# A change to a kernel

A Trainium2 kernel in Tile. Each change is traced through the code before it is run; then its result is given, and at the end why.

## The inputs

From the reference program:

~~~python
D_MODEL = 4096
BATCH = 1
SEQ = 256
DEPTH = 1
CHUNK = 64
LEFT_CHUNKS = 8
BAND = LEFT_CHUNKS + 1
ATT_WIDTH = D_MODEL // 2
CONV_WIDTH = D_MODEL - ATT_WIDTH
N_HEADS = 16
HEAD_DIM = ATT_WIDTH // N_HEADS
MAX_REL = 256
CONV_K = 31
PLE_DIM = 256
EPS = 1e-6
NEG_INF = -1e30
IN_COLS = 4 * ATT_WIDTH + 3 * CONV_WIDTH
kernel_name = "hymba_chunked_attn_conformer_conv_block"
_drawn_inputs = setup_inputs
def setup_inputs(seed: int = 0) -> dict:
    key = jax.random.key(seed)
    ks = jax.random.split(key, 20)
    n = jax.random.normal
    f = jnp.float32
    return {
        "x": n(ks[0], (BATCH, SEQ, D_MODEL), f),
        "p": n(ks[1], (DEPTH, BATCH, SEQ, PLE_DIM), f),
        "norm_in_g": 1.0 + 0.05 * n(ks[2], (DEPTH, D_MODEL), f),
        "w_in": n(ks[3], (DEPTH, D_MODEL, IN_COLS), f) * D_MODEL ** -0.5,
        "rel_table": 0.1 * n(ks[4], (DEPTH, N_HEADS, 2 * MAX_REL + 1), f),
        "w_dw": n(ks[5], (DEPTH, CONV_K, CONV_WIDTH), f) * CONV_K ** -0.5,
        "b_dw": 0.02 * n(ks[6], (DEPTH, CONV_WIDTH), f),
        "conv_ln_g": 1.0 + 0.05 * n(ks[7], (DEPTH, CONV_WIDTH), f),
        "conv_ln_b": 0.02 * n(ks[8], (DEPTH, CONV_WIDTH), f),
        "w_pw": n(ks[9], (DEPTH, CONV_WIDTH, CONV_WIDTH), f) * CONV_WIDTH ** -0.5,
        "b_pw": 0.02 * n(ks[10], (DEPTH, CONV_WIDTH), f),
        "attn_out_g": 1.0 + 0.05 * n(ks[11], (DEPTH, ATT_WIDTH), f),
        "conv_out_g": 1.0 + 0.05 * n(ks[12], (DEPTH, CONV_WIDTH), f),
        "w_out": n(ks[13], (DEPTH, D_MODEL, D_MODEL), f) * D_MODEL ** -0.5,
        "ple_norm_g": 1.0 + 0.05 * n(ks[14], (DEPTH, D_MODEL), f),
        "w_ple_gate": n(ks[15], (DEPTH, D_MODEL, D_MODEL), f) * D_MODEL ** -0.5,
        "b_ple_gate": 0.02 * n(ks[16], (DEPTH, D_MODEL), f),
        "w_ple": n(ks[17], (DEPTH, PLE_DIM, D_MODEL), f) * PLE_DIM ** -0.5,
        "final_g": 1.0 + 0.05 * n(ks[18], (D_MODEL,), f),
    }
def setup_inputs(seed=0):
    import zlib
    import numpy as np
    out = dict(_drawn_inputs(seed))
    spreads = {}
    factors = {'b_dw': 3.814,
     'conv_ln_g': 2.827,
     'conv_ln_b': 8.0,
     'b_pw': 5.087,
     'attn_out_g': 3.434,
     'conv_out_g': 3.451,
     'ple_norm_g': 27.21,
     'b_ple_gate': 64.0}
    for name, (base, spread) in spreads.items():
        noise = np.random.default_rng([zlib.crc32(name.encode()), seed]).standard_normal(out[name].shape)
        drawn = base * np.exp(spread * noise) if base else spread * noise
        out[name] = __import__('jax').numpy.asarray(drawn.astype(out[name].dtype))
    for name, factor in factors.items():
        out[name] = (out[name] * factor).astype(out[name].dtype)
    return out
~~~

## The kernel

This version passes the check below. Parts that the changes do not touch are left out, as marked.

~~~python
from collections import deque
from contextlib import ExitStack
from functools import partial
import concourse.bass as bass
import concourse.tile as tile
from concourse import mybir
from concourse.masks import make_identity
from concourse._compat import with_exitstack
F32 = mybir.dt.float32
F32R = mybir.dt.float32r
AF = mybir.ActivationFunctionType
ALU = mybir.AluOpType
AX = mybir.AxisListType
P = 128
NB = 512
KC = 2
FIRST = 2
WARM = 5
EPS = 1e-6
NEG = -1e30
@with_exitstack
def hybrid_block(
# ... lines 23 to 44 left out
):
    nc = tc.nc
    _, T, D = x.shape
    NH = T // P
    AW = attn_out_g.shape[1]
    CW = conv_out_g.shape[1]
    H = rel_table.shape[1]
    HD = AW // H
    TAPS = w_dw.shape[1]
    PAD = TAPS - 1
    PLE = p.shape[3]
    KD = D // P
    KCW = CW // P
    GH = NB // HD
    MAXR = (rel_table.shape[2] - 1) // 2
    assert HD == P and NH == 2
    cpool = ctx.enter_context(tc.tile_pool(name="cpool", bufs=1))
    big = ctx.enter_context(tc.tile_pool(name="big", bufs=12))
    act = ctx.enter_context(tc.tile_pool(name="act", bufs=8))
    wpool = ctx.enter_context(tc.tile_pool(name="wpool", bufs=5))
    ps_acc = ctx.enter_context(tc.tile_pool(name="ps_acc", bufs=4, space=bass.MemoryType.PSUM))
    ps_tmp = ctx.enter_context(tc.tile_pool(name="ps_tmp", bufs=4, space=bass.MemoryType.PSUM))
    first_scratch = ExitStack()
    spool = first_scratch.enter_context(tc.tile_pool(name="spool", bufs=2))
    def tmp_psum():
        return ps_tmp.tile([P, 512], F32, tag="tmp", name="tmp_ps")
    pin = tc.keep_in_program_order
    gin_rows = spool.tile([KD, P], F32, name="gin_rows", bufs=1)
    nc.sync.dma_start(gin_rows, norm_in_g[0].rearrange("(k q) -> k q", q=P))
    o_q, o_k, o_v, o_za = 0, AW, 2 * AW, 3 * AW
    o_a, o_g, o_zc = 4 * AW, 4 * AW + CW, 4 * AW + 2 * CW
    w_in0 = w_in[0]
    x_first = act.tile([P, NH, NB], F32, tag="act", name="xin")
    w_first = []
    for k in range(FIRST):
        t = wpool.tile([P, KC, NB], F32, tag="w", name="wt")
# ... lines 81 to 86 left out
    idle = spool.tile([P, NB], mybir.dt.bfloat16, name="idle", bufs=1)
    nc.vector.memset(idle, 0.0)
    idle_out = cpool.tile([P, 1], F32, name="idle_out")
    pin(nc.scalar.activation(idle_out, idle[:, :1], AF.Identity))
    idle_ps = tmp_psum()
    for _ in range(WARM):
        pin(nc.tensor.matmul(idle_ps, idle[:, :P], idle, start=True, stop=True))
    ident = cpool.tile([P, P], F32, name="ident")
    make_identity(nc, ident)
    mean_w = spool.tile([P, P], F32, name="mean_w", bufs=1)
    nc.gpsimd.memset(mean_w, 1.0 / CW)
    ones = spool.tile([P, P], F32, name="ones", bufs=1)
    nc.gpsimd.memset(ones, 1.0)
    mhalf = cpool.tile([P, NH], F32, name="mhalf")
    nc.gpsimd.memset(mhalf, -0.5)
    def rsqrt(dst, src, n):
        nc.vector.tensor_scalar(dst, src, 1.0 / n, EPS, ALU.mult, ALU.add)
        nc.gpsimd.tensor_tensor(dst, dst, mhalf[:, : dst.shape[1]], ALU.pow)
    gin_ps = tmp_psum()
    nc.tensor.transpose(gin_ps[:, :KD], gin_rows, ident[:KD, :KD])
    g_in = cpool.tile([P, KD], F32, name="g_in")
    pin(nc.vector.tensor_copy(g_in, gin_ps[:, :KD]))
    def big_tile():
        return big.tile([P, 4, 2, T], F32R, tag="big", name="big_t")
    def split_from_psum(dst, i, src, scale):
        hi, lo = dst[:, i, 0, :], dst[:, i, 1, :]
        return (
            nc.scalar.activation(hi, src, AF.Identity, scale=scale),
            nc.vector.scalar_tensor_tensor(
                lo, src, scale, hi.bitcast(F32), ALU.mult, ALU.subtract
            ),
        )
    def transposed(src, blocks, then=lambda ins: None):
        pt = tmp_psum()
        for i, b in enumerate(blocks):
            for h in range(NH):
                then(
                    nc.tensor.transpose(
                        pt[:, i * T + h * P : i * T + (h + 1) * P],
                        src[:, h, b * P : (b + 1) * P],
                        ident,
                    )
                )
        return [pt[:, i * T : (i + 1) * T] for i in range(len(blocks))]
    def transposed_split(src, dst, g, col0, **kw):
        for pair in range(2):
            blocks = (2 * pair, 2 * pair + 1)
            for b, pt in zip(blocks, transposed(src, blocks, **kw)):
                split_from_psum(dst, b, pt, g[:, col0 + b : col0 + b + 1])
    later = deque()
    def fill(n):
        for _ in range(min(n, len(later))):
            later.popleft()()
    def weight_parts(w, col, k0, kc, tiles=None):
        wt = wpool.tile([P, KC, NB], F32, tag="w", name="wt")
        nc.sync.dma_start(
            wt[:, :kc, :],
            w[k0 * P : (k0 + kc) * P, col : col + NB].rearrange("(k q) n -> q k n", q=P),
        )
        return parts_of(wt, kc, tiles)[0]
    def part_tiles():
        return [wpool.tile([P, KC, NB], F32R, tag=tag, name=tag, bufs=3) for tag in ("wh", "wl")]
    def parts_of(wt, kc, tiles=None):
        if tiles is None:
            tiles = part_tiles()
        wh, wl = tiles
        made = (
            nc.scalar.copy(wh[:, :kc, :], wt[:, :kc, :]),
            nc.vector.tensor_tensor(
                wl[:, :kc, :], wt[:, :kc, :], wh[:, :kc, :].bitcast(F32), ALU.subtract
            ),
        )
        return (wh, wl), made
    def accumulate(acc, h, lhs, kb, wh, wl, k, kblocks, kinds=range(3)):
        t, i = lhs[kb // 4], kb % 4
        xh = t[:, i, 0, h * P : (h + 1) * P]
        xl = t[:, i, 1, h * P : (h + 1) * P]
        for kind in kinds:
            a, b = ((xh, wh), (xl, wh), (xh, wl))[kind]
            nc.tensor.matmul(
                acc, a, b[:, k, :],
                start=kb == 0 and kind == 0, stop=kb == kblocks - 1 and kind == 2,
            )
    def product(w, col, lhs, kblocks, pool=None, tag="acc", ahead=None, lag=(), given=()):
        acc = [
            (pool or ps_acc).tile([P, NB], F32, tag=tag, name=f"acc{h}") for h in range(NH)
        ]
        starts = list(range(len(given))) + list(range(len(given), kblocks, KC))
        kept = starts[len(starts) - len(lag) :] if lag else []
        held = []
        for k0 in starts:
            kc = 1 if k0 < len(given) else min(KC, kblocks - k0)
            if k0 < len(given):
                wh, wl = given[k0]
                for kind in range(3):
                    for h in range(NH):
                        accumulate(acc[h], h, lhs, k0, wh, wl, 0, kblocks, (kind,))
                continue
            keep = k0 in kept
            wh, wl = weight_parts(w, col, k0, kc, lag[kept.index(k0)] if keep else None)
            if keep:
                held.append((k0, kc, wh, wl))
            for k in range(kc):
                for h in range(1 if keep else NH):
                    accumulate(acc[h], h, lhs, k0 + k, wh, wl, k, kblocks)
                if ahead and given and k0 + k == len(given):
                    ahead(k0)
            if ahead:
                ahead(k0 + kc)
            fill(2)
        def rest():
            for k0, kc, wh, wl in held:
                for k in range(kc):
                    accumulate(acc[1], 1, lhs, k0 + k, wh, wl, k, kblocks)
        return (acc, rest) if lag else acc
    def combine(dst, at, pts, g):
        s = spool.tile([P, NB], F32, tag="row", name="s_comb", bufs=3)
        a = spool.tile([P, NB], F32, tag="row", name="a_comb", bufs=3)
        nc.scalar.activation(a[:, :T], pts[0], AF.Identity, scale=g[:, :1])
        a00, a10 = a[:, :P], a[:, P:T]
        s3, s5, s2, s4 = (s[:, i * P : (i + 1) * P] for i in range(4))
        stt = nc.vector.scalar_tensor_tensor
        nc.vector.tensor_tensor(s3, a00, a10, ALU.subtract)
        stt(s5, pts[1][:, P:], g[:, 1:2], a10, ALU.mult, ALU.subtract)
        stt(s2, s5, -1.0, a00, ALU.mult, ALU.subtract)
        stt(s4, pts[1][:, :P], g[:, 1:2], s2, ALU.mult, ALU.add)
        hi, lo = dst[:, at : at + 2, 0, :], dst[:, at : at + 2, 1, :]
        src = s.rearrange("q (i t) -> q i t", t=T)
        nc.scalar.copy(hi, src)
        nc.vector.tensor_tensor(lo, src, hi.bitcast(F32), ALU.subtract)
    def pair_parts(src):
        tiles = [spool.tile([P, 2, NB], F32R, tag=tag, name=tag, bufs=2) for tag in ("uh", "ul")]
        return parts_of(src, 2, tiles)[0]
    def mixed_product(w, col, lhs, comb, order, after=None):
        c = [[ps_acc.tile([P, NB], F32, tag="acc", name=f"acc{h}{j}") for j in range(2)] for h in range(NH)]
        helper = {}
        begun, ends = set(), {}
        for n, (_, seven) in enumerate(order):
            for name in ("P1", "P5", "P6", "P7", "P2", "P3", "P4") if seven else ("P2", "P3", "P4", "X"):
                ends[name] = n
        banks = {"P2": c[0][0], "P3": c[0][1], "P4": c[1][0], "X": c[1][1]}
        made = []
        def add(name, x, w2, n, final):
            for kind, (a, b) in enumerate(((x[0], w2[0]), (x[1], w2[0]), (x[0], w2[1]))):
                made.append(
                    nc.tensor.matmul(
                        banks[name], a, b, start=name not in begun,
                        stop=final and ends[name] == n and kind == 2,
                    )
                )
                begun.add(name)
        def block(kb, h):
            t = lhs[kb // 4]
            return [t[:, kb % 4, q, h * P : (h + 1) * P] for q in range(2)]
        for n, (pair, seven) in enumerate(order):
            wts = []
            for k in range(2):
                wt = wpool.tile([P, 2, NB], F32, tag="w", name="wt")
                kb = 2 * pair + k
                nc.sync.dma_start(
                    wt,
                    w[kb * P : (kb + 1) * P, col : col + 2 * NB].rearrange("q (j n) -> q j n", n=NB),
                )
                wts.append(wt)
            if not seven:
                for k in range(2):
                    wh, wl = parts_of(wts[k], 2)[0]
                    for j in range(2):
                        for h in range(NH):
                            name = (("P2", "P3"), ("P4", "X"))[h][j]
                            add(name, block(2 * pair + k, h), (wh[:, j], wl[:, j]), n, k == 1)
                continue
            if not helper:
                for name in ("P1", "P5", "P7", "P6"):
                    helper[name] = ps_tmp.tile([P, NB], F32, tag="tmp", name=f"acc_{name}")
                banks.update(helper)
            w0, w1 = wts
            ua = spool.tile([P, 2, NB], F32, tag="u", name="ua")
            ub = spool.tile([P, 2, NB], F32, tag="u", name="ub")
            plus = partial(nc.vector.tensor_tensor, op=ALU.add)
            w0h, w0l = parts_of(w0, 1)[0]
            plus(ua[:, 0], w0[:, 0], w0[:, 1])
# ... lines 269 to 273 left out
            ubh, ubl = pair_parts(ub)
            first = len(made)
            def s_of(i):
                t, at = comb(pair)
                return [t[:, at + i // 2, q, (i % 2) * P : (i % 2 + 1) * P] for q in range(2)]
            k0, k1 = 2 * pair, 2 * pair + 1
            add("P1", block(k0, 0), (w0h[:, 0], w0l[:, 0]), n, True)
            add("P5", s_of(1), (uah[:, 0], ual[:, 0]), n, True)
            add("P7", s_of(0), (uah[:, 1], ual[:, 1]), n, True)
            add("P2", block(k1, 0), (w1h[:, 0], w1l[:, 0]), n, True)
            add("P3", s_of(3), (w1h[:, 1], w1l[:, 1]), n, True)
            add("P6", s_of(2), (ubh[:, 0], ubl[:, 0]), n, True)
            add("P4", block(k1, 1), (ubh[:, 1], ubl[:, 1]), n, True)
            if after is not None and len(begun) and first >= 0 and not getattr(add, "tied", False):
                tc.add_manual_dep(
                    made[first].ins, after.ins.name,
                    mybir.DependencyInfo(mybir.DependencyClass.NoSync, mybir.DependencyReason.DATA),
                    reason="transposes before helpers",
                )
                add.tied = True
        return c, helper
    def square_sum(dst, src):
        junk = spool.tile([P, NB], mybir.dt.bfloat16, tag="junk", name="junk")
        nc.scalar.activation(junk, src, AF.Square, accum_out=dst)
    def rstd_of(partial, n, name):
        r = cpool.tile([P, partial.shape[1]], F32, name=name)
        nc.vector.tensor_reduce(r, partial, AX.X, ALU.add)
        rsqrt(r, r, n)
        return r
    ssq_x = cpool.tile([P, NH, D // NB], F32, name="ssq_x")
    xT = []
    squares = [[partial(square_sum, ssq_x[:, h, :1], x_first[:, h, :]) for h in range(NH)]]
    def load_x(c):
        xin = act.tile([P, NH, NB], F32, tag="act", name="xin")
        loaded = nc.sync.dma_start(
            xin, x[0, :, c * NB : (c + 1) * NB].rearrange("(h q) n -> q h n", q=P)
        )
        xT.append(big_tile())
        if c == 1:
            pin(loaded)
            transposed_split(xin, xT[-1], g_in, 4 * c, then=pin)
        else:
            transposed_split(xin, xT[-1], g_in, 4 * c)
        squares.append(
            [partial(square_sum, ssq_x[:, h, c : c + 1], xin[:, h, :]) for h in range(NH)]
        )
        while len(squares) > (0 if c == D // NB - 1 else 2):
            later.extend(squares.pop(0))
    def first_operands():
        given = []
        xT.append(big_tile())
        for blocks in ((0,), (1,), (2, 3)):
# ... lines 326 to 335 left out
    rows = [(conv_ln_g, KCW), (conv_ln_b, KCW), (b_dw, KCW), (attn_out_g, AW // P),
            (conv_out_g, KCW), (ple_norm_g, KD)]
    n_rows = sum(n for _, n in rows)
    at = [sum(n for _, n in rows[:i]) for i in range(len(rows))]
    prm_rows = spool.tile([n_rows, P], F32, name="prm_rows", bufs=1)
    DWC = 4
    DWR = TAPS * KCW // DWC
    dw_rows = spool.tile([DWR, DWC, P], F32, tag="stage", name="dw_rows")
    def load_parameters():
        for (src, n), r0 in zip(rows, at):
            nc.sync.dma_start(prm_rows[r0 : r0 + n, :], src[0].rearrange("(k q) -> k q", q=P))
        taps = w_dw[0].rearrange("t (b j q) -> (t b) j q", j=DWC, q=P)
        for lo, hi in ((0, DWR // 32 * 32), (DWR // 32 * 32, DWR)):
            nc.sync.dma_start(dw_rows[lo:hi], taps[lo:hi])
    def load_ahead(kb):
        if kb == KD // 2:
            load_parameters()
        if kb % 4 == 2 and kb // 4 + 1 < D // NB:
            load_x(kb // 4 + 1)
    given, made = first_operands()
# ... lines 356 to 358 left out
    r_x = rstd_of(ssq_x, D, "r_x")
    prm_ps = tmp_psum()
    nc.tensor.transpose(prm_ps[:, :n_rows], prm_rows, ident[:n_rows, :n_rows])
    prm = cpool.tile([P, n_rows], F32, name="prm")
    nc.vector.tensor_copy(prm, prm_ps[:, :n_rows])
    ln_g, ln_b, bdw, ga, gc, gp = (prm[:, a : a + n] for a, (_, n) in zip(at, rows))
    dw = spool.tile([P, KCW, TAPS], F32, name="dw", bufs=1)
# ... lines 366 to 375 left out
    def conv_tap(cv, uT, i, b, k):
        if k == 0:
            nc.vector.tensor_scalar(
                cv[:, i, :], uT[:, i, :T], dw[:, b, 0:1], bdw[:, b : b + 1], ALU.mult, ALU.add
            )
        else:
            nc.vector.scalar_tensor_tensor(
                cv[:, i, :], uT[:, i, k : k + T], dw[:, b, k : k + 1], cv[:, i, :],
                ALU.mult, ALU.add,
            )
    def glu_conv(c):
        accg = product(w_in0, o_g + c * NB, xT, KD) if c else gate_0
        sg = spool.tile([P, NH, NB], F32, tag="stage", name="sg")
# ... lines 389 to 391 left out
        uT = spool.tile([P, 4, PAD + T], F32, tag="hd", name="uT", bufs=5)
# ... lines 393 to 397 left out
        for pair in range(2):
# ... lines 399 to 410 left out
        cv = act.tile([P, 4, T], F32, tag="act", name="cv")
# ... lines 412 to 416 left out
    def layer_norm_swish():
        add = nc.gpsimd.tensor_tensor
        st = {}
        def hd_tile(name):
            return spool.tile([P, 4, T], F32, tag="hd", name=name, bufs=5)
        def fold(s):
            add(s[:, :2, :], s[:, :2, :], s[:, 2:, :], ALU.add)
            add(s[:, 0, :], s[:, 0, :], s[:, 1, :], ALU.add)
            return s[:, 0, :]
        def stat(key, m):
            st[key] = cpool.tile([P, T], F32, tag="ln_stat", name=key)
            nc.scalar.copy(st[key], m)
        def mean(s):
            m = tmp_psum()
            nc.tensor.matmul(m[:, :T], mean_w, fold(s), start=True, stop=True)
            stat("mu", m[:, :T])
        def total(c):
            if c == 0:
                st["s"] = hd_tile("lnsum")
                add(st["s"], conv[0], conv[1], ALU.add)
            elif c > 1:
                add(st["s"], st["s"], conv[c], ALU.add)
        def center(c, i):
            cv = conv[c]
            nc.vector.tensor_tensor(cv[:, i, :], cv[:, i, :], st["mu"], ALU.subtract)
        def square(c):
            s = hd_tile("sq")
            nc.scalar.activation(s, conv[c], AF.Square)
            if c == 0:
                st["q"] = s
            else:
                add(st["q"], st["q"], s, ALU.add)
        def variance(s):
            s = fold(s)
            m = tmp_psum()
            for h in range(NH):
                nc.tensor.matmul(
                    m[:, h : h + 1], s[:, h * P : (h + 1) * P], mean_w[:, :1],
                    start=True, stop=True,
                )
            st["r"] = cpool.tile([P, NH], F32, name="r_ln")
            rsqrt(st["r"], m[:, :NH], 1)
        def spread(s):
            m = tmp_psum()
            for h in range(NH):
                d = s[:, 0, h * P : (h + 1) * P]
                nc.vector.tensor_scalar(d, ident, st["r"][:, h : h + 1], None, ALU.mult)
                nc.tensor.matmul(m[:, h * P : (h + 1) * P], ones, d, start=True, stop=True)
            stat("rs", m[:, :T])
        def swish(c, i):
            cv, b = conv[c], 4 * c + i
            nc.vector.tensor_tensor(cv[:, i, :], cv[:, i, :], st["rs"], ALU.mult)
            nc.scalar.activation(
                cv[:, i, :], cv[:, i, :], AF.Silu,
                scale=ln_g[:, b : b + 1], bias=ln_b[:, b : b + 1],
            )
        def split(c, i):
            if i == 0:
                uS.append(big_tile())
            hi, lo = uS[c][:, i, 0, :], uS[c][:, i, 1, :]
            nc.scalar.copy(hi, conv[c][:, i, :])
            nc.vector.tensor_tensor(lo, conv[c][:, i, :], hi.bitcast(F32), ALU.subtract)
        n = len(conv)
        rest = [lambda: None] * 4
        later.extend(partial(total, c) for c in range(n))
# ... lines 482 to 494 left out
    y_a = []
    ssq_a = cpool.tile([P, NH, AW // NB], F32, name="ssq_a")
    def to_heads(acc, name):
        st = spool.tile([P, NH, NB], F32, tag="stage", name="st")
        for h in range(NH):
            nc.scalar.activation(st[:, h, :], acc[h], AF.Identity, scale=r_x[:, h : h + 1])
        t = spool.tile([P, GH, T], F32, tag="hd", name=name, bufs=5)
        for pair in range(GH // 2):
# ... lines 503 to 515 left out
    def attention(g, qT, kT, v, bias):
        y = act.tile([P, NH, NB], F32, tag="act", name="y_a")
        for hd in range(GH):
# ... lines 519 to 521 left out
            s = spool.tile([P, P + T], F32, tag="s", name="s")
            nm = spool.tile([P, NH], F32, tag="nm", name="nm")
            den = spool.tile([P, NH], F32, tag="den", name="den")
# ... lines 525 to 539 left out
            pT = spool.tile([P, 3 * P], F32, tag="pT", name="pT")
# ... lines 541 to 553 left out
    def heads(g):
        bias = spool.tile([P, GH, T], F32, tag="hd", name="bias", bufs=5)
# ... lines 556 to 568 left out
        v = spool.tile([P, NH, NB], F32, tag="hd", name="v", bufs=5)
# ... lines 570 to 575 left out
    for g in range(n_g):
        if g + 1 < n_g:
            glu_conv(g + 1)
        else:
            layer_norm_swish()
        heads(g)
    r_a = rstd_of(ssq_a, AW, "r_a")
    def broadcast_row(src, n0, n):
        t = spool.tile([P, n], F32, tag="row", name="row", bufs=3)
        nc.sync.dma_start(
            t, bass.AP(tensor=src.tensor, offset=src.offset + n0, ap=[[0, P], [1, n]])
        )
        return t
    fill(len(later))
    first_scratch.close()
    spool = ctx.enter_context(tc.tile_pool(name="lpool", bufs=2))
    y_c = []
    ssq_c = cpool.tile([P, NH, CW // NB], F32, name="ssq_c")
    for c in range(CW // NB):
        row = broadcast_row(b_pw, c * NB, NB)
        acc = product(w_pw[0], c * NB, uS, KCW)
        y = act.tile([P, NH, NB], F32, tag="act", name="y_c")
        for h in range(NH):
            nc.vector.tensor_tensor(y[:, h, :], acc[h], row, ALU.add)
            square_sum(ssq_c[:, h, c : c + 1], y[:, h, :])
        y_c.append(y)
    r_c = rstd_of(ssq_c, CW, "r_c")
    def gated(y, col, r_y):
        acc = product(w_in0, col, xT, KD)
        sz = spool.tile([P, NH, NB], F32, tag="stage", name="sz")
        for h in range(NH):
            nc.scalar.activation(sz[:, h, :], acc[h], AF.Silu, scale=r_x[:, h : h + 1])
            nc.vector.scalar_tensor_tensor(
                y[:, h, :], y[:, h, :], r_y[:, h : h + 1], sz[:, h, :], ALU.mult, ALU.mult
            )
    def to_operand(y, g, c):
        yT.append(big_tile())
        transposed_split(y, yT[-1], g, 4 * c)
    yT = []
    for c, y in enumerate(y_a):
        gated(y, o_za + c * NB, r_a)
        to_operand(y, ga, c)
    for c, y in enumerate(y_c):
        gated(y, o_zc + c * NB, r_c)
    for c, y in enumerate(y_c):
        to_operand(y, gc, c)
    hs, hT, hS = [], [], []
    last_transpose = []
    def hT_last(ins):
        last_transpose[:] = [ins]
    ssq_h = cpool.tile([P, NH, D // NB], F32, name="ssq_h")
    for c in range(D // NB):
        hc = act.tile([P, NH, NB], F32, tag="act", name="hc")
        nc.sync.dma_start(
            hc, x[0, :, c * NB : (c + 1) * NB].rearrange("(h q) n -> q h n", q=P)
        )
        acc = product(w_out[0], c * NB, yT, KD)
        for h in range(NH):
            nc.vector.tensor_tensor(hc[:, h, :], acc[h], hc[:, h, :], ALU.add)
            square_sum(ssq_h[:, h, c : c + 1], hc[:, h, :])
        t = big_tile()
        if c % 2 == 0:
            hS.append(big_tile())
        for pair in range(2):
            blocks = (2 * pair, 2 * pair + 1)
            pts = transposed(hc, blocks, then=hT_last)
            for b, pt in zip(blocks, pts):
                split_from_psum(t, b, pt, gp[:, 4 * c + b : 4 * c + b + 1])
            if pair == 0 and c < D // NB - 1:
                combine(hS[c // 2], 2 * (c % 2), pts, gp[:, 4 * c : 4 * c + 2])
        hs.append(hc)
        hT.append(t)
    r_h = rstd_of(ssq_h, D, "r_h")
    pin = spool.tile([P, NH, PLE], F32, tag="stage", name="pin")
    nc.sync.dma_start(pin, p[0, 0].rearrange("(h q) n -> q h n", q=P))
    pT = spool.tile([P, PLE // P, 2, T], F32R, tag="pT_in", name="pT_in", bufs=1)
    ppt = tmp_psum()
    for b in range(PLE // P):
        for h in range(NH):
            nc.tensor.transpose(
                ppt[:, b * T + h * P : b * T + (h + 1) * P], pin[:, h, b * P : (b + 1) * P], ident
            )
        split_from_psum(pT, b, ppt[:, b * T : (b + 1) * T], 1.0)
    n_f = D // NB
    ssq_f = cpool.tile([P, NH, n_f], F32, name="ssq_f")
    def add_gated(c, h, acc, pacc, row, fg):
        hc, gt = hs[c][:, h, :], gts[h]
        nc.vector.scalar_tensor_tensor(gt, acc, r_h[:, h : h + 1], row, ALU.mult, ALU.add)
        nc.scalar.activation(gt, gt, AF.Sigmoid)
        nc.vector.tensor_tensor(gt, pacc, gt, ALU.mult)
        last = c == n_f - 1
        (nc.vector if last else nc.gpsimd).tensor_tensor(hc, hc, gt, ALU.add)
        square_sum(ssq_f[:, h, c : c + 1], hc)
        if not last:
            nc.gpsimd.tensor_tensor(hc, hc, fg, ALU.mult)
    def finish(h, fg):
        r = rstd_of(ssq_f[:, h : h + 1, :], D, f"r_f{h}")
        for c in range(n_f - 1, -1, -1):
            hc = hs[c][:, h, :]
            if c == n_f - 1:
                nc.vector.scalar_tensor_tensor(hc, hc, r, fg, ALU.mult, ALU.mult)
            elif c % 2:
                nc.vector.tensor_scalar(hc, hc, r, None, ALU.mult)
            else:
                nc.scalar.activation(hc, hc, AF.Identity, scale=r)
            nc.sync.dma_start(out[0, h * P : (h + 1) * P, c * NB : (c + 1) * NB], hc)
    def add_gated_pair(c0, c, helper):
        rows = [broadcast_row(b_ple_gate, (c0 + j) * NB, NB) for j in range(2)]
        z = [spool.tile([P, 2, NB], F32, tag="stage", name="z") for _ in range(2)]
        tt, stt = nc.vector.tensor_tensor, nc.vector.scalar_tensor_tensor
        r = [r_h[:, h : h + 1] for h in range(NH)]
        z00, z01, z10, z11 = z[0][:, 0], z[0][:, 1], z[1][:, 0], z[1][:, 1]
        nc.scalar.copy(z10, helper["P1"])
        stt(z00, helper["P1"], r[0], rows[0], ALU.mult, ALU.add)
        tt(z10, helper["P6"], z10, ALU.add)
        tt(z01, helper["P5"], z10, ALU.add)
        stt(z01, z01, r[0], rows[1], ALU.mult, ALU.subtract)
        tt(z10, helper["P7"], z10, ALU.add)
        tt(z11, helper["P5"], z10, ALU.add)
        stt(z10, z10, r[1], rows[0], ALU.mult, ALU.add)
        stt(z11, z11, r[1], rows[1], ALU.mult, ALU.subtract)
        pacc = [
            product(w_ple[0], (c0 + j) * NB, [pT], PLE // P, pool=ps_tmp, tag="tmp")
            for j in range(2)
        ]
        for j in range(2):
            fg = broadcast_row(final_g, (c0 + j) * NB, NB)
            for h in range(NH):
                gt, hc = z[h][:, j], hs[c0 + j][:, h, :]
                stt(gt, c[h][j], r[h], gt, ALU.mult, ALU.subtract if j else ALU.add)
                nc.scalar.activation(gt, gt, AF.Sigmoid)
                tt(gt, pacc[j][h], gt, ALU.mult)
                tt(hc, hc, gt, ALU.add)
                square_sum(ssq_f[:, h, c0 + j : c0 + j + 1], hc)
                tt(hc, hc, fg, ALU.mult)
    def units(text):
        return [(int(u.rstrip("*")), u.endswith("*")) for u in text.split()]
    first_order = units("1 3 5 7 0* 9 2* 4* 11 6* 13 8* 10* 15 12* 14")
    order = units("1 0* 3 2* 5 4* 7 6* 9 8* 11 10* 13 12* 15 14")
    for c0 in range(0, n_f - 2, 2):
        add_gated_pair(
            c0,
            *mixed_product(
                w_ple_gate[0], c0 * NB, hT, lambda pair: (hS[pair // 4], pair % 4),
                order if c0 else first_order, None if c0 else last_transpose[0],
            ),
        )
    for c in range(n_f - 2, n_f):
        row = broadcast_row(b_ple_gate, c * NB, NB)
        fg = broadcast_row(final_g, c * NB, NB)
        pacc = product(w_ple[0], c * NB, [pT], PLE // P, pool=ps_tmp, tag="tmp")
        gt = spool.tile([P, NH, NB], F32, tag="stage", name="gt")
        gts = [gt[:, h, :] for h in range(NH)]
        if c < n_f - 1:
            acc = product(w_ple_gate[0], c * NB, hT, KD)
            for h in range(NH):
                add_gated(c, h, acc[h], pacc[h], row, fg)
        else:
            keep = [big_tile().rearrange("q a b t -> q (a b t)") for _ in range(4)]
            lag = [
                [t[:, i * KC * NB : (i + 1) * KC * NB].rearrange("q (k n) -> q k n", n=NB) for i in range(2)]
                for t in keep
            ] + [None] * 3
            acc, rest = product(w_ple_gate[0], c * NB, hT, KD, lag=lag)
            add_gated(c, 0, acc[0], pacc[0], row, fg)
            rest()
            finish(0, fg)
            add_gated(c, 1, acc[1], pacc[1], row, fg)
            finish(1, fg)
_INS = ['x', 'p', 'norm_in_g', 'w_in', 'rel_table', 'w_dw', 'b_dw', 'conv_ln_g', 'conv_ln_b',
        'w_pw', 'b_pw', 'attn_out_g', 'conv_out_g', 'w_out', 'ple_norm_g', 'w_ple_gate',
        'b_ple_gate', 'w_ple', 'final_g']
_OUTS = [((1, 256, 4096), 'float32')]
def kernel(**inputs):
# ... lines 750 to 756 left out
    for name in _INS:
        a = _np.ascontiguousarray(inputs[name])
        arrays[f"in_{name}_dram"] = a
        args.append(nc.dram_tensor(f"in_{name}_dram", a.shape, _mybir.dt.from_np(a.dtype), kind="ExternalInput").ap())
    for i, (shape, dtype) in enumerate(_OUTS):
        dt = _mybir.dt.from_np(_np.dtype(dtype))
        args.append(nc.dram_tensor(f"out_{i}_dram", shape, dt, kind="ExternalOutput").ap())
# ... lines 764 to 769 left out
~~~

## The check

Each version is built for the chip and then run in the instruction-level simulator with its race detector on. The run must end, and the outputs must be finite and agree with the reference within bounds. A version can fail by a data race, a semaphore race, a deadlock, NaN or inf, wrong values, a read of memory that it has not written, or a refusal by the build. The simulator fills memory that was never written with NaN and refuses most reads of bytes that still belong to an earlier tile. Tile gives a tile its slot at its first write; tiles of one tag take their slots in the order in which the code first writes them, while other ready work may be reordered; a deadlock over slots is found when the kernel is built.

## Change 1, to the kernel above

~~~diff
--- before.py
+++ after.py
@@ -116,17 +116,19 @@
                 lo, src, scale, hi.bitcast(F32), ALU.mult, ALU.subtract
             ),
         )
+    last_transpose = []
     def transposed(src, blocks, then=lambda ins: None):
         pt = tmp_psum()
         for i, b in enumerate(blocks):
             for h in range(NH):
-                then(
+                last_transpose[:] = [
                     nc.tensor.transpose(
                         pt[:, i * T + h * P : i * T + (h + 1) * P],
                         src[:, h, b * P : (b + 1) * P],
                         ident,
                     )
-                )
+                ]
+                then(*last_transpose)
         return [pt[:, i * T : (i + 1) * T] for i in range(len(blocks))]
     def transposed_split(src, dst, g, col0, **kw):
         for pair in range(2):
@@ -167,7 +169,7 @@
                 acc, a, b[:, k, :],
                 start=kb == 0 and kind == 0, stop=kb == kblocks - 1 and kind == 2,
             )
-    def product(w, col, lhs, kblocks, pool=None, tag="acc", ahead=None, lag=(), given=()):
+    def product(w, col, lhs, kblocks, pool=None, tag="acc", ahead=None, lag=(), given=(), fills=2):
         acc = [
             (pool or ps_acc).tile([P, NB], F32, tag=tag, name=f"acc{h}") for h in range(NH)
         ]
@@ -193,31 +195,62 @@
                     ahead(k0)
             if ahead:
                 ahead(k0 + kc)
-            fill(2)
+            fill(fills)
         def rest():
             for k0, kc, wh, wl in held:
                 for k in range(kc):
                     accumulate(acc[1], 1, lhs, k0 + k, wh, wl, k, kblocks)
         return (acc, rest) if lag else acc
-    def combine(dst, at, pts, g):
+    def combined_parts(dst, at, a, a01, a11, g):
         s = spool.tile([P, NB], F32, tag="row", name="s_comb", bufs=3)
-        a = spool.tile([P, NB], F32, tag="row", name="a_comb", bufs=3)
-        nc.scalar.activation(a[:, :T], pts[0], AF.Identity, scale=g[:, :1])
-        a00, a10 = a[:, :P], a[:, P:T]
+        a00, a10 = a[:, :P], a[:, P:]
         s3, s5, s2, s4 = (s[:, i * P : (i + 1) * P] for i in range(4))
         stt = nc.vector.scalar_tensor_tensor
         nc.vector.tensor_tensor(s3, a00, a10, ALU.subtract)
-        stt(s5, pts[1][:, P:], g[:, 1:2], a10, ALU.mult, ALU.subtract)
+        stt(s5, a11, g, a10, ALU.mult, ALU.subtract)
         stt(s2, s5, -1.0, a00, ALU.mult, ALU.subtract)
-        stt(s4, pts[1][:, :P], g[:, 1:2], s2, ALU.mult, ALU.add)
+        stt(s4, a01, g, s2, ALU.mult, ALU.add)
         hi, lo = dst[:, at : at + 2, 0, :], dst[:, at : at + 2, 1, :]
         src = s.rearrange("q (i t) -> q i t", t=T)
         nc.scalar.copy(hi, src)
         nc.vector.tensor_tensor(lo, src, hi.bitcast(F32), ALU.subtract)
+    def combine(dst, at, pts, g):
+        a = spool.tile([P, NB], F32, tag="row", name="a_comb", bufs=3)
+        nc.scalar.activation(a[:, :T], pts[0], AF.Identity, scale=g[:, :1])
+        combined_parts(dst, at, a[:, :T], pts[1][:, :P], pts[1][:, P:], g[:, 1:2])
+    def combine_again(dst, at, t, i):
+        a = spool.tile([P, NB], F32, tag="row", name="a_comb", bufs=3)
+        nc.vector.tensor_tensor(
+            a.rearrange("q (i t) -> q i t", t=T), t[:, i : i + 2, 0, :].bitcast(F32),
+            t[:, i : i + 2, 1, :].bitcast(F32), ALU.add,
+        )
+        combined_parts(dst, at, a[:, :T], a[:, T : T + P], a[:, T + P :], 1.0)
+    def comb_tile(combs):
+        if len(combs) < D // NB // 2 - 1:
+            combs.append(big_tile())
+        else:
+            combs.append(spool.tile([P, 4, 2, T], F32R, tag="comb", name="comb_t", bufs=1))
+    def operand(src, g, c, tiles, combs):
+        t = big_tile()
+        if c % 2 == 0:
+            comb_tile(combs)
+        for pair in range(2):
+            blocks = (2 * pair, 2 * pair + 1)
+            pts = transposed(src, blocks)
+            for b, pt in zip(blocks, pts):
+                split_from_psum(t, b, pt, g[:, b : b + 1])
+            if pair == 0 and c < D // NB - 1:
+                combine(combs[c // 2], 2 * (c % 2), pts, g[:, :2])
+        tiles.append(t)
     def pair_parts(src):
         tiles = [spool.tile([P, 2, NB], F32R, tag=tag, name=tag, bufs=2) for tag in ("uh", "ul")]
         return parts_of(src, 2, tiles)[0]
-    def mixed_product(w, col, lhs, comb, order, after=None):
+    def units(text):
+        return [(int(u.rstrip("*")), u.endswith("*")) for u in text.split()]
+    steady = units("1 0* 3 2* 5 4* 7 6* 9 8* 11 10* 13 12* 15 14")
+    delayed = units("1 3 5 7 0* 9 2* 11 4* 13 6* 15 8* 10 12 14")
+    late = units("1 3 5 7 9 11 13 15 0* 2 4* 6 8* 10* 12 14")
+    def mixed_product(w, col, lhs, comb, order, on_helpers, ahead=None, fills=0, on_begin=None):
         c = [[ps_acc.tile([P, NB], F32, tag="acc", name=f"acc{h}{j}") for j in range(2)] for h in range(NH)]
         helper = {}
         begun, ends = set(), {}
@@ -238,7 +271,10 @@
         def block(kb, h):
             t = lhs[kb // 4]
             return [t[:, kb % 4, q, h * P : (h + 1) * P] for q in range(2)]
+        last_seven = max(n for n, (_, seven) in enumerate(order) if seven)
         for n, (pair, seven) in enumerate(order):
+            if ahead:
+                ahead(pair)
             wts = []
             for k in range(2):
                 wt = wpool.tile([P, 2, NB], F32, tag="w", name="wt")
@@ -255,8 +291,10 @@
                         for h in range(NH):
                             name = (("P2", "P3"), ("P4", "X"))[h][j]
                             add(name, block(2 * pair + k, h), (wh[:, j], wl[:, j]), n, k == 1)
+                fill(fills)
                 continue
-            if not helper:
+            begins = not helper
+            if begins:
                 for name in ("P1", "P5", "P7", "P6"):
                     helper[name] = ps_tmp.tile([P, NB], F32, tag="tmp", name=f"acc_{name}")
                 banks.update(helper)
@@ -274,7 +312,7 @@
             ubh, ubl = pair_parts(ub)
             first = len(made)
             def s_of(i):
-                t, at = comb(pair)
+                t, at = comb[pair // 4], pair % 4
                 return [t[:, at + i // 2, q, (i % 2) * P : (i % 2 + 1) * P] for q in range(2)]
             k0, k1 = 2 * pair, 2 * pair + 1
             add("P1", block(k0, 0), (w0h[:, 0], w0l[:, 0]), n, True)
@@ -284,14 +322,18 @@
             add("P3", s_of(3), (w1h[:, 1], w1l[:, 1]), n, True)
             add("P6", s_of(2), (ubh[:, 0], ubl[:, 0]), n, True)
             add("P4", block(k1, 1), (ubh[:, 1], ubl[:, 1]), n, True)
-            if after is not None and len(begun) and first >= 0 and not getattr(add, "tied", False):
+            if begins and on_begin:
+                on_begin()
+            if begins:
                 tc.add_manual_dep(
-                    made[first].ins, after.ins.name,
+                    made[first].ins, last_transpose[0].ins.name,
                     mybir.DependencyInfo(mybir.DependencyClass.NoSync, mybir.DependencyReason.DATA),
-                    reason="transposes before helpers",
+                    reason="transposes before the helpers take their banks",
                 )
-                add.tied = True
-        return c, helper
+            if n == last_seven:
+                on_helpers(helper)
+            fill(fills)
+        return c
     def square_sum(dst, src):
         junk = spool.tile([P, NB], mybir.dt.bfloat16, tag="junk", name="junk")
         nc.scalar.activation(junk, src, AF.Square, accum_out=dst)
@@ -600,62 +642,83 @@
             square_sum(ssq_c[:, h, c : c + 1], y[:, h, :])
         y_c.append(y)
     r_c = rstd_of(ssq_c, CW, "r_c")
-    def gated(y, col, r_y):
-        acc = product(w_in0, col, xT, KD)
-        sz = spool.tile([P, NH, NB], F32, tag="stage", name="sz")
-        for h in range(NH):
-            nc.scalar.activation(sz[:, h, :], acc[h], AF.Silu, scale=r_x[:, h : h + 1])
-            nc.vector.scalar_tensor_tensor(
-                y[:, h, :], y[:, h, :], r_y[:, h : h + 1], sz[:, h, :], ALU.mult, ALU.mult
+    tt, stt = nc.vector.tensor_tensor, nc.vector.scalar_tensor_tensor
+    def helper_sums(helper, z):
+        z01, z10, z11 = z[0][:, 1], z[1][:, 0], z[1][:, 1]
+        nc.scalar.copy(z10, helper["P1"])
+        tt(z10, helper["P6"], z10, ALU.add)
+        tt(z01, helper["P5"], z10, ALU.add)
+        tt(z10, helper["P7"], z10, ALU.add)
+        tt(z11, helper["P5"], z10, ALU.add)
+    def sum_tiles():
+        return [spool.tile([P, 2, NB], F32, tag="stage", name="z") for _ in range(NH)]
+    xS = []
+    for c in range(D // NB - 1):
+        if c % 2 == 0:
+            comb_tile(xS)
+        combine_again(xS[c // 2], 2 * (c % 2), xT[c], 0)
+    def gated(ys, c0, col, r_y, order):
+        z = sum_tiles()
+        def on_helpers(helper):
+            nc.scalar.copy(z[0][:, 0], helper["P1"])
+            helper_sums(helper, z)
+        acc = mixed_product(w_in0, col + c0 * NB, xT, xS, order, on_helpers, fills=2)
+        for h, j in ((0, 0), (1, 0), (0, 1), (1, 1)):
+            zz, y = z[h][:, j], ys[c0 + j][:, h, :]
+            tt(zz, acc[h][j], zz, ALU.subtract if j else ALU.add)
+            nc.scalar.activation(zz, zz, AF.Silu, scale=r_x[:, h : h + 1])
+            later.append(partial(stt, y, y, r_y[:, h : h + 1], zz, ALU.mult, ALU.mult))
+    for ys, o_z, r_y in ((y_a, o_za, r_a), (y_c, o_zc, r_c)):
+        for c0 in range(0, len(ys), 2):
+            gated(ys, c0, o_z, r_y, delayed if ys is y_a and c0 == 0 else steady)
+    fill(len(later))
+    yT, yS = [], []
+    def y_ahead(pair):
+        while len(yT) < min(pair // 2 + 2, D // NB):
+            c = len(yT)
+            y, g, at = (y_a[c], ga, 4 * c) if c < len(y_a) else (y_c[c - len(y_a)], gc, 4 * (c - len(y_a)))
+            operand(y, g[:, at : at + 4], c, yT, yS)
+    hs, hT, hS = [], [], []
+    ssq_h = cpool.tile([P, NH, D // NB], F32, name="ssq_h")
+    for c0 in range(0, D // NB, 2):
+        for j in range(2):
+            hc = act.tile([P, NH, NB], F32, tag="act", name="hc")
+            c = c0 + j
+            nc.sync.dma_start(
+                hc, x[0, :, c * NB : (c + 1) * NB].rearrange("(h q) n -> q h n", q=P)
             )
-    def to_operand(y, g, c):
-        yT.append(big_tile())
-        transposed_split(y, yT[-1], g, 4 * c)
-    yT = []
-    for c, y in enumerate(y_a):
-        gated(y, o_za + c * NB, r_a)
-        to_operand(y, ga, c)
-    for c, y in enumerate(y_c):
-        gated(y, o_zc + c * NB, r_c)
-    for c, y in enumerate(y_c):
-        to_operand(y, gc, c)
-    hs, hT, hS = [], [], []
-    last_transpose = []
-    def hT_last(ins):
-        last_transpose[:] = [ins]
-    ssq_h = cpool.tile([P, NH, D // NB], F32, name="ssq_h")
-    for c in range(D // NB):
-        hc = act.tile([P, NH, NB], F32, tag="act", name="hc")
-        nc.sync.dma_start(
-            hc, x[0, :, c * NB : (c + 1) * NB].rearrange("(h q) n -> q h n", q=P)
-        )
-        acc = product(w_out[0], c * NB, yT, KD)
-        for h in range(NH):
-            nc.vector.tensor_tensor(hc[:, h, :], acc[h], hc[:, h, :], ALU.add)
-            square_sum(ssq_h[:, h, c : c + 1], hc[:, h, :])
-        t = big_tile()
-        if c % 2 == 0:
-            hS.append(big_tile())
-        for pair in range(2):
-            blocks = (2 * pair, 2 * pair + 1)
-            pts = transposed(hc, blocks, then=hT_last)
-            for b, pt in zip(blocks, pts):
-                split_from_psum(t, b, pt, gp[:, 4 * c + b : 4 * c + b + 1])
-            if pair == 0 and c < D // NB - 1:
-                combine(hS[c // 2], 2 * (c % 2), pts, gp[:, 4 * c : 4 * c + 2])
-        hs.append(hc)
-        hT.append(t)
+            hs.append(hc)
+        def on_helpers(helper):
+            z = sum_tiles()
+            h00, h01, h10, h11 = (hs[c0 + j][:, h, :] for h in range(NH) for j in range(2))
+            tt(h00, helper["P1"], h00, ALU.add)
+            helper_sums(helper, z)
+            tt(h01, h01, z[0][:, 1], ALU.subtract)
+            tt(h10, h10, z[1][:, 0], ALU.add)
+            tt(h11, h11, z[1][:, 1], ALU.subtract)
+        acc = mixed_product(
+            w_out[0], c0 * NB, yT, yS, steady if c0 else late, on_helpers,
+            ahead=None if c0 else y_ahead, fills=2,
+        )
+        for h, j in ((0, 0), (1, 0), (0, 1), (1, 1)):
+            hc = hs[c0 + j][:, h, :]
+            tt(hc, acc[h][j], hc, ALU.add)
+            later.append(partial(square_sum, ssq_h[:, h, c0 + j : c0 + j + 1], hc))
+    fill(len(later))
     r_h = rstd_of(ssq_h, D, "r_h")
-    pin = spool.tile([P, NH, PLE], F32, tag="stage", name="pin")
-    nc.sync.dma_start(pin, p[0, 0].rearrange("(h q) n -> q h n", q=P))
-    pT = spool.tile([P, PLE // P, 2, T], F32R, tag="pT_in", name="pT_in", bufs=1)
-    ppt = tmp_psum()
-    for b in range(PLE // P):
-        for h in range(NH):
-            nc.tensor.transpose(
-                ppt[:, b * T + h * P : b * T + (h + 1) * P], pin[:, h, b * P : (b + 1) * P], ident
-            )
-        split_from_psum(pT, b, ppt[:, b * T : (b + 1) * T], 1.0)
+    pT = []
+    def embedding():
+        pin = spool.tile([P, NH, PLE], F32, tag="row", name="pin", bufs=3)
+        nc.sync.dma_start(pin, p[0, 0].rearrange("(h q) n -> q h n", q=P))
+        pT.append(hS[-1][:, 2:, :, :])
+        for b, pt in enumerate(transposed(pin, range(PLE // P))):
+            split_from_psum(pT[0], b, pt, 1.0)
+    def h_ahead(pair):
+        while len(hT) < min(pair // 2 + 2, D // NB):
+            c = len(hT)
+            operand(hs[c], gp[:, 4 * c : 4 * c + 4], c, hT, hS)
+            if len(hT) == D // NB:
+                embedding()
     n_f = D // NB
     ssq_f = cpool.tile([P, NH, n_f], F32, name="ssq_f")
     def add_gated(c, h, acc, pacc, row, fg):
@@ -679,51 +742,45 @@
             else:
                 nc.scalar.activation(hc, hc, AF.Identity, scale=r)
             nc.sync.dma_start(out[0, h * P : (h + 1) * P, c * NB : (c + 1) * NB], hc)
-    def add_gated_pair(c0, c, helper):
-        rows = [broadcast_row(b_ple_gate, (c0 + j) * NB, NB) for j in range(2)]
-        z = [spool.tile([P, 2, NB], F32, tag="stage", name="z") for _ in range(2)]
-        tt, stt = nc.vector.tensor_tensor, nc.vector.scalar_tensor_tensor
-        r = [r_h[:, h : h + 1] for h in range(NH)]
-        z00, z01, z10, z11 = z[0][:, 0], z[0][:, 1], z[1][:, 0], z[1][:, 1]
-        nc.scalar.copy(z10, helper["P1"])
-        stt(z00, helper["P1"], r[0], rows[0], ALU.mult, ALU.add)
-        tt(z10, helper["P6"], z10, ALU.add)
-        tt(z01, helper["P5"], z10, ALU.add)
-        stt(z01, z01, r[0], rows[1], ALU.mult, ALU.subtract)
-        tt(z10, helper["P7"], z10, ALU.add)
-        tt(z11, helper["P5"], z10, ALU.add)
-        stt(z10, z10, r[1], rows[0], ALU.mult, ALU.add)
-        stt(z11, z11, r[1], rows[1], ALU.mult, ALU.subtract)
+    def gated_pair(c0, order, ahead):
+        z = sum_tiles()
+        rows, fgs = [], []
+        def on_begin():
+            rows.extend(broadcast_row(b_ple_gate, (c0 + j) * NB, NB) for j in range(2))
+        def on_helpers(helper):
+            stt(z[0][:, 0], helper["P1"], r_h[:, :1], rows[0], ALU.mult, ALU.add)
+            helper_sums(helper, z)
+            for h, j in ((1, 0), (0, 1), (1, 1)):
+                zz = z[h][:, j]
+                stt(
+                    zz, zz, r_h[:, h : h + 1], rows[j],
+                    ALU.mult, ALU.subtract if j else ALU.add,
+                )
+            fgs.extend(broadcast_row(final_g, (c0 + j) * NB, NB) for j in range(2))
+        acc = mixed_product(
+            w_ple_gate[0], c0 * NB, hT, hS, order, on_helpers, ahead=ahead, fills=4,
+            on_begin=on_begin,
+        )
         pacc = [
-            product(w_ple[0], (c0 + j) * NB, [pT], PLE // P, pool=ps_tmp, tag="tmp")
+            product(w_ple[0], (c0 + j) * NB, pT, PLE // P, pool=ps_tmp, tag="tmp", fills=0)
             for j in range(2)
         ]
-        for j in range(2):
-            fg = broadcast_row(final_g, (c0 + j) * NB, NB)
-            for h in range(NH):
-                gt, hc = z[h][:, j], hs[c0 + j][:, h, :]
-                stt(gt, c[h][j], r[h], gt, ALU.mult, ALU.subtract if j else ALU.add)
-                nc.scalar.activation(gt, gt, AF.Sigmoid)
-                tt(gt, pacc[j][h], gt, ALU.mult)
-                tt(hc, hc, gt, ALU.add)
-                square_sum(ssq_f[:, h, c0 + j : c0 + j + 1], hc)
-                tt(hc, hc, fg, ALU.mult)
-    def units(text):
-        return [(int(u.rstrip("*")), u.endswith("*")) for u in text.split()]
-    first_order = units("1 3 5 7 0* 9 2* 4* 11 6* 13 8* 10* 15 12* 14")
-    order = units("1 0* 3 2* 5 4* 7 6* 9 8* 11 10* 13 12* 15 14")
+        todo = []
+        for h, j in ((0, 0), (1, 0), (0, 1), (1, 1)):
+            gt, hc = z[h][:, j], hs[c0 + j][:, h, :]
+            stt(gt, acc[h][j], r_h[:, h : h + 1], gt, ALU.mult, ALU.subtract if j else ALU.add)
+            nc.scalar.activation(gt, gt, AF.Sigmoid)
+            later.append(partial(tt, gt, pacc[j][h], gt, ALU.mult))
+            todo.append(partial(tt, hc, hc, gt, ALU.add))
+            todo.append(partial(square_sum, ssq_f[:, h, c0 + j : c0 + j + 1], hc))
+            todo.append(partial(tt, hc, hc, fgs[j], ALU.mult))
+        later.extend(todo)
     for c0 in range(0, n_f - 2, 2):
-        add_gated_pair(
-            c0,
-            *mixed_product(
-                w_ple_gate[0], c0 * NB, hT, lambda pair: (hS[pair // 4], pair % 4),
-                order if c0 else first_order, None if c0 else last_transpose[0],
-            ),
-        )
+        gated_pair(c0, steady if c0 else late, None if c0 else h_ahead)
     for c in range(n_f - 2, n_f):
         row = broadcast_row(b_ple_gate, c * NB, NB)
         fg = broadcast_row(final_g, c * NB, NB)
-        pacc = product(w_ple[0], c * NB, [pT], PLE // P, pool=ps_tmp, tag="tmp")
+        pacc = product(w_ple[0], c * NB, pT, PLE // P, pool=ps_tmp, tag="tmp")
         gt = spool.tile([P, NH, NB], F32, tag="stage", name="gt")
         gts = [gt[:, h, :] for h in range(NH)]
         if c < n_f - 1:
~~~

### Trace

1. The diff in order.
 - `transposed` records its newest transpose in `last_transpose`. `product` gains `fills`.
 - `combine` is split into `combined_parts`, `combine` and `combine_again` (tag "row").
 - `comb_tile` adds tag "comb" (one slot). `operand` makes one tile and its combination. The unit orders move up.
 - `mixed_product` gains callbacks, `ahead`, fills, and a manual dependency per call.
 - The z gates, `w_out` and the gate pairs now all use `mixed_product`, with deferred work in `later`. `pT_in` is dropped: `pT` becomes half of the last `hS` tile.

2. Algebra. The old code gave block 00 = P1 + P2, 01 = P3 − (P5+P1+P6), 10 = P4 + (P7+P6+P1), 11 = X − (P5+P7+P6+P1). `helper_sums` builds z10 = P1, then +P6; z01 = P5+z10; z10 += P7; z11 = P5+z10. `gated` does `acc - zz` for j=1 and `acc + zz` for j=0, with z00 copied from P1. `w_out` adds P1 to h00, subtracts z01 and z11, and adds z10. `gated_pair` scales z by r and subtracts or adds rows, then ends with `acc*r - gt` for j=1, so the row comes back positive. All four agree with the old formulas, and each op has at most one PSUM tensor input on VectorE.

3. Combination operands. `combine_again` sums hi and lo of blocks 0 and 1 into `a`: columns 0–127 are a00, 128–255 a10, `a[:, T:T+P]` a01, the rest a11. `combine` passes the same four, with g for the second block; here g is 1.0 because `xT` already holds the scaling. Starred pairs are even: pair 2c reads tile c//2 at 2(c%2), which is where it is written. Pair 14 (c=7) is never starred, so the missing combination for c=7 is not read.

4. Are y and h operands ready before their blocks? In `late`, pair 1 asks for 2 tiles, 3 for 3, 5 for 4, 7 for 5, 9 for 6, 11 for 7, 13 for 8. Pair 13 reads kb 26 and 27, tile 6: made. The first starred unit, 0*, is at n=8, after all transposes. `embedding` runs when `len(hT)` is 8; by then `hS[-1]` is the tile made at c=6, and only its blocks 0–1 were written. `pT` takes blocks 2–3, writes both halves for b=0,1, and `product` reads exactly those with lhs index 0.

5. Slots of "big" (12). xT 8 plus uS 4 fill it; after `w_pw`, three xS tiles take uS slots: 11. Then yT/yS and hT/hS are 11 each, with the previous set's last readers earlier in the program. `keep` takes four: 12 − 8 hT leaves four, since hS is dead by then. "comb" goes xS[3], yS[3], hS[3], each first written after the previous one's last matmul is traced. No cycle appears.

6. Slots of "act" (8). y_a and y_c hold all eight, yet the DMAs of hc0 and hc1 stand ahead of the y transposes in the text. Does this lock? No other act tile is first written between them, and the transposes need only big and ps_tmp slots. They do not depend on hc, whose first reader is `on_helpers` at n=13. Weight loads and transposes are ready work and may go ahead; y_a[0] and y_a[1] are then released. It closes.

7. PSUM banks. ps_acc: the four accumulators are read by four ops traced directly after each `mixed_product`. ps_tmp: the four helpers are read in `on_helpers` after the last seven-product unit (n=13), where `ends` gives their stop. `pacc` then takes four banks, read by the first four items of `later`. The next pair's helpers begin at n=1, and n=0 ends with `fill(4)`, which issues exactly those four. For c=6 the new `pacc` matmuls precede the fill, but the reads they wait for need only older matmuls and sigmoids, so VectorE proceeds.

8. "stage" (2) and deferred work. `gated` defers four multiplies that read z; the next z is first written at n=13, after 13 fills of two. `gated_pair` defers 16; four units drain them. At c=6, `gt` is written after 16 fills of two in the gate product. `fill(len(later))` stands before the y transposes and before `r_h`. The last deferred `ssq_f` columns, 4–5, drain in c=6, ahead of `finish`.

9. "row" (3). In a pair, two `rows` live from `on_begin` to `on_helpers`; their reads are traced before the two `fgs` loads. At the next pair's n=1, one slot is free and the second row waits for `fgs[0]`, released after ten deferred items. Those items do not read the new rows, whose readers come at n=13. The load waits, without a cycle.

10. Manual dependency. `made[first]` is a matmul behind an earlier-traced transpose on TensorE; `load_x` calls `transposed`, so the list is never empty. Repeating an old target in later calls adds an already ordered edge. `then(*last_transpose)` still passes one instruction to `pin`. The inner `pin` of `embedding` is local.

11. Space, in bytes. big 12×8192 = 98304; act 8×4096 = 32768; w 20480; wh and wl 24576: 176128. Old lpool: row 6144, stage 8192, junk 2048, u 8192, uh/ul 16384, pT_in 4096 = 45056, sum 221184. New: comb 8192 replaces pT_in, so 49152, sum 225280. Printed cpool tiles add about 2656 (ident 512, prm 448, ln_stat 1024, g_in 128, small ones): 227936. The Trainium skill gives 224 KiB active, 229376, with about 208 KiB usable after the descriptor scratch. The passing version already needs 223840, so the scratch figure cannot be binding here. About 1440 bytes remain under 224 KiB. Left-out cpool tiles in attention and heads cannot be counted, so this place stays open but narrow.

12. Names and data. `spool` is rebound to lpool before `comb_tile` or `combine` runs, and closures see that binding. `tt`, `stt`, `steady`, `late` are defined before use. `on_helpers` in `w_out` runs within its own c0 trip. z00 is unwritten in `w_out` but never read there.

13. Weighing. No arithmetic, bank or slot fault was found. The riskiest new access is `pT` inside the last `hS` tile; the c=6 `combine` at 0 and the `[:, 2:]` slice keep the bytes disjoint. The residual risks are the SBUF total, then the early hc loads. The forecast is a pass.

Verdict before the run: it passes the check (chance of passing: 79 in 100).

### Result

The version passed the check. It also gave the right result on a Trainium2 chip.

## Why change 1 passed

A near version deadlocked:

~~~text
DeadlockException: Deadlock detected!
Tile pin_14619 (needed by I-14620, InstDMACopy from kernel.py::716) is waiting for a slot of tag 'stage' of pool 'lpool' (bufs=2); all of that tag's slots are held by z_13753, z_13754.
Tile row_14777 (needed by I-14778, InstDMACopy from kernel.py::627) is waiting for a slot of tag 'row' (without tag= or offset=, a tile's tag is its name) of pool 'lpool' (bufs=3); all of that tag's slots are held by row_14543, row_14545, row_14775.
[cut]
~~~

From that version to this one:

~~~diff
--- before.py
+++ after.py
@@ -707,15 +707,17 @@
     fill(len(later))
     r_h = rstd_of(ssq_h, D, "r_h")
+    pT = []
+    def embedding():
+        pin = spool.tile([P, NH, PLE], F32, tag="row", name="pin", bufs=3)
+        nc.sync.dma_start(pin, p[0, 0].rearrange("(h q) n -> q h n", q=P))
+        pT.append(hS[-1][:, 2:, :, :])
+        for b, pt in enumerate(transposed(pin, range(PLE // P))):
+            split_from_psum(pT[0], b, pt, 1.0)
     def h_ahead(pair):
         while len(hT) < min(pair // 2 + 2, D // NB):
             c = len(hT)
             operand(hs[c], gp[:, 4 * c : 4 * c + 4], c, hT, hS)
-    pT = []
-    def embedding():
-        pin = spool.tile([P, NH, PLE], F32, tag="stage", name="pin")
-        nc.sync.dma_start(pin, p[0, 0].rearrange("(h q) n -> q h n", q=P))
-        pT.append(hS[-1][:, 2:, :, :])
-        for b, pt in enumerate(transposed(pin, range(PLE // P))):
-            split_from_psum(pT[0], b, pt, 1.0)
+            if len(hT) == D // NB:
+                embedding()
     n_f = D // NB
     ssq_f = cpool.tile([P, NH, n_f], F32, name="ssq_f")
@@ -760,6 +762,4 @@
             on_begin=on_begin,
         )
-        if not pT:
-            embedding()
         pacc = [
             product(w_ple[0], (c0 + j) * NB, pT, PLE // P, pool=ps_tmp, tag="tmp", fills=0)
~~~

The place most easily broken is where `embedding` takes a slot for `pin`. In the near version `embedding` ran under `if not pT:`, after `mixed_product` had returned. By then `on_helpers` had written both `z` tiles at n=13 of `late`, and "stage" has two slots. The `z` tiles are freed by readers such as `tt(gt, pacc[j][h], gt, ALU.mult)`. These need `pacc`, whose matmuls read `pT`, which comes from `pin`, which waits for "stage". The message names the first wait directly: `pin_14619` waits for "stage", held by `z_13753, z_13754`.

The second wait, `row_14777` behind `row_14543, row_14545, row_14775`, is likely a consequence: the held rows are probably two `fgs` and the next pair's first row, kept by deferred work behind the stuck `pacc`.

Now `h_ahead` calls `embedding` when `len(hT) == D // NB`, at pair 13, n=6 of `late`. That precedes the first starred unit, n=8, where `on_begin` loads rows, and n=13, where `z` is written. `pin` uses "row", whose earlier users `a_comb` and `s_comb` need no later tile to finish. Its 2048 bytes equal that tag's slot.

The deciding rule comes from the code and the message: a tile must not wait for a slot whose holders' release needs that tile's result.

The trace in hindsight. The forecast was right, but no step asked which tag `pin` uses or what holds its slots. Step 4 came nearest, placing `embedding` at eight `hT` tiles and before the first starred unit; step 9 counted "row" without `pin`.

Step 7 is false in one number: "after the last seven-product unit (n=13)". In `delayed` the last starred unit, `8*`, is n=12; `steady` and `late` give 13. It also says that the four accumulators are read directly after each `mixed_product`; in `gated_pair` the two `pacc` products are traced in between, though they take `ps_tmp` banks. The conclusion is unaffected by either.

Step 6 says that the transposes need only big and ps_tmp slots. For the first pair of blocks, `combine` also reads the ps_tmp tile, so freeing that tile needs "row" slots too. None of these waits for `hc`.

The space doubt of step 11, which rested partly on left-out cpool tiles, and the early `hc` loads of step 6 are settled by the pass.

To carry over. When a change moves a load into deferred or pipelined work, list what holds every slot of its tag at that point, and check that at least one of the holders can be released without the result of that load.
